# A change to a kernel

A Trainium2 kernel in raw Bass. Each change is traced through the code before it is run; then its result is given, and at the end why.

## The inputs

From the reference program:

~~~python
D_MODEL = 1024
BATCH = 1
SEQ = 512
DEPTH = 1
MEM_LEN = 256
CONV_CH = D_MODEL
CONV_K = 31
DIFF_HEADS = D_MODEL // 128
DIFF_HEAD_DIM = 64
DIFF_V_DIM = 2 * DIFF_HEAD_DIM
DIFF_WIDTH = DIFF_HEADS * DIFF_V_DIM
X_HEADS = 4
X_HEAD_DIM = D_MODEL // X_HEADS
X_WIDTH = X_HEADS * X_HEAD_DIM
N_BRANCH = 3
Q_BLOCK = 128
IN_SIZES = (
    2 * CONV_CH,
    CONV_CH,
    DIFF_WIDTH,
    DIFF_WIDTH,
    DIFF_WIDTH,
    DIFF_WIDTH,
    X_WIDTH,
    X_WIDTH,
    N_BRANCH * D_MODEL,
)
IN_COLS = sum(IN_SIZES)
IN_SPLITS = tuple(int(c) for c in np.cumsum(IN_SIZES)[:-1])
MIX_A = D_MODEL // 2
MIX_B = D_MODEL - MIX_A
CHUNK = 128
A_GROUPS = 4
A_GROUP_DIM = MIX_A // A_GROUPS
B_HEAD_DIM = 64
B_HEADS = MIX_B // B_HEAD_DIM
LORA_W = 64
LORA_A = 64
LORA_G = 160
RWKV_COLS = 3 * MIX_B + LORA_W + LORA_A + LORA_G
IN_COLS_2 = 2 * MIX_A + RWKV_COLS
FFN_HIDDEN = ((8 * D_MODEL + 3 * 256 - 1) // (3 * 256)) * 256
ALPHA = (2 * DEPTH) ** 0.25
LN_EPS = 1e-5
def setup_inputs(seed=0):
    out = dict(first_inputs(seed))
    for name, value in second_inputs(seed + 1).items():
        if name != "x":
            out[name + "_2"] = value
    return out
def setup_inputs(seed=0):
    import zlib
    import numpy as np
    out = dict(_drawn_inputs(seed))
    spreads = {}
    factors = {'mem_norm_g': 8.0,
     'conv_dw_b': 7.106,
     'conv_ln_g': 5.176,
     'conv_ln_b': 31.511,
     'diff_qn_g': 4.538,
     'diff_kn_g': 4.833,
     'lambda_q1': 3.237,
     'lambda_q2': 200.0,
     'diff_subln_g': 4.407,
     'x_qn_g': 8.0,
     'x_kn_g': 8.0,
     'emb_ln_b_2': 2.793,
     'b_ada_2': 4.839,
     'sg_ln_g_2': 29.589,
     'sg_ln_b_2': 64.0,
     'b_s_2': 7.138,
     'w_up_2': 8.0,
     'a0_2': 8.0,
     'a_up_2': 3.065,
     'k_k_2': 182.474,
     'k_a_2': 8.0,
     'r_k_2': 3.428,
     'lnx_g_2': 28.423,
     'lnx_b_2': 64.0,
     'ln1_b_2': 2.82,
     'ln2_b_2': 2.905}
    for name, (base, spread) in spreads.items():
        noise = np.random.default_rng([zlib.crc32(name.encode()), seed]).standard_normal(out[name].shape)
        drawn = base * np.exp(spread * noise) if base else spread * noise
        out[name] = __import__('jax').numpy.asarray(drawn.astype(out[name].dtype))
    for name, factor in factors.items():
        out[name] = (out[name] * factor).astype(out[name].dtype)
    return out
~~~

## The kernel

This version passes the check below. Parts that the changes do not touch are left out, as marked.

~~~python
import itertools
import math
import numpy as np
import concourse.bass as bass
from concourse import mybir
FP32 = mybir.dt.float32
FP32R = mybir.dt.float32r
ACT = mybir.ActivationFunctionType
ALU = mybir.AluOpType
AX = mybir.AxisListType.X
P = 128
D = 1024
S = 512
M = 256
KT = D // P
TT = S // P
MT = M // P
CONV_K = 31
PAD = CONV_K - 1
HEADS = 8
HALF = 64
X_HEADS = 4
X_DIM = D // X_HEADS
LAMBDA_INIT = 0.8 - 0.6 * math.exp(-0.3 * 0)
MIX = D // 2
FW = MIX // P
FFN = ((8 * D + 3 * 256 - 1) // (3 * 256)) * 256
FT = FFN // P
ALPHA = 2 ** 0.25
# ... lines 30 to 35 stand in the diff
RAW, SPLIT = 4, 3
LEAD = {1: 5, 2: 6}
DV_AT = {0: 0, 5: 1}
SHIFT_ORDER = (12, 13, 14, 0, 4, 1, 5, 8, 9, 2, 6, 10, 3, 7, 11)
OUT_FEEDS = (4, 8, 12)
HEAD_STEPS = {6: 1, 7: 3, 8: 2, 9: 2, 10: 2, 11: 2, 12: 2, 13: 2, 14: 2}
PE_HEAD_STEPS = HEAD_STEPS | {10: 0, 11: 4}
SEVENS = tuple(n for n in range(2, FT) if n % 3)
STEPS = ("B11", "T2", "T3", "T1", "T4", "B21", "B22")
HALVES = ("g0", "g1", "u0", "u1")
SUM_OF = {"T2": "S2", "T3": "S3", "T1": "S1", "B22": "S4"}
AHEAD = 4
GATES_AT = 17
ROW_SPOT = {"emb": "even", "ln1": "odd", "ln2": "even", "sg": "sg"}
Y_AT_STEP = {8: (0, 1), 9: (2,), 10: (3,), 11: (4,), 12: (5,), 13: (6,)}
COLUMN_VECTORS = [
    ("norm_g", D), ("mem_norm_g", D), ("conv_dw_b", D), ("conv_ln_g", D), ("conv_ln_b", D),
    ("diff_qn_g", HALF), ("diff_kn_g", HALF), ("diff_subln_g", P), ("x_qn_g", X_DIM), ("x_kn_g", X_DIM),
    ("emb_ln_g_2", D), ("emb_ln_b_2", D), ("mu_shift_2", 1824), ("w0_2", MIX), ("a0_2", MIX),
    ("k_k_2", MIX), ("k_a_2", MIX), ("r_k_2", MIX), ("lnx_g_2", MIX), ("lnx_b_2", MIX),
    ("ln1_g_2", D), ("ln1_b_2", D), ("b_ada_2", 6 * D), ("conv_dw", CONV_K * D),
]
COLUMN_AT = {}
_n = 0
for _name, _size in COLUMN_VECTORS:
    COLUMN_AT[_name] = _n
    _n += -(-_size // P)
N_COLUMNS = _n
W_IN_AT = {"conv_a": 0, "conv_b": 1024, "conv_gate": 2048, "dq": 3072, "dk": 4096, "dv": 5120,
           "d_gate": 6144, "xq": 7168, "x_gate": 8192, "merge": 9216}
GATE_OF = {0: 0, 1: 2, 2: 1}
KEY_PAIRS = {4: ((0, 0), (0, 1)), 5: ((0, 2), (0, 3)), 7: ((1, 0), (1, 1), (1, 2), (1, 3))}
MEMORY_AT = {1: 0, 2: 1, 3: 3}
MEMORY_LO = [(1, 24), (2, 8), (2, 24), (3, 8)]
def unit_plan():
    plan = []
    ada = [(("ada", v, k), "w_ada_2", "A", 0, v * D + k * P) for v in range(6) for k in range(KT)]
    def f(label, array, column):
        plan.append((label, array, "F", 0, column))
    def t(label, array, column):
        for pair in range(KT // 2):
            plan.append(((*label, pair), array, "T", 256 * pair, column))
    def a():
        if ada:
            plan.append(ada.pop(0))
    def project(branch, w):
        for d in range(KT + LEAD[branch]):
            if d >= LEAD[branch]:
                f(("proj", branch, d - LEAD[branch]), w, (d - LEAD[branch]) * P)
                a()
            if d < KT:
                f(("merge", branch, d), "w_in", W_IN_AT["merge"] + GATE_OF[branch] * D + d * P)
                a()
    for n in range(KT):
        f(("conv_b", n), "w_in", W_IN_AT["conv_b"] + n * P)
        f(("conv_a", n), "w_in", W_IN_AT["conv_a"] + n * P)
        for half, pair in KEY_PAIRS.get(n, ()):
            plan.append((("xk", half, pair), "w_mem_kv", "T", 256 * pair, half * 512))
        f(("conv_gate", n), "w_in", W_IN_AT["conv_gate"] + n * P)
        f(("merge", 0, n), "w_in", W_IN_AT["merge"] + GATE_OF[0] * D + n * P)
    for half in range(2):
        t(("xv", half), "w_mem_kv", D + half * 512)
    for n in range(4):
        f(("x_gate", n), "w_in", W_IN_AT["x_gate"] + n * P)
    for h in range(X_HEADS):
        for c in range(2):
            f(("xq", 2 * h + c), "w_in", W_IN_AT["xq"] + (2 * h + c) * P)
            if h:
                a()
        for c in range(2) if h > 1 else ():
            f(("x_gate", 2 * h + c), "w_in", W_IN_AT["x_gate"] + (2 * h + c) * P)
            a()
        for d in (range(KT - 2), range(KT - 2, KT))[h] if h < 2 else ():
            f(("proj", 0, d), "w_conv_proj", d * P)
            a()
    project(1, "w_x_proj")
    for h in range(HEADS):
        f(("dq", h), "w_in", W_IN_AT["dq"] + h * P)
        a()
        f(("dk", h), "w_in", W_IN_AT["dk"] + h * P)
# ... lines 116 to 133 left out
    for n in range(FT):
        plan.append((("ffn_out", n), "w_ffn_out_2", "O", n * P, 0))
    assert not ada
# ... lines 137 to 140 left out
TILES = {"xk": MT, "xv": MT, "dv": TT, "w_out": TT, "pv": TT, "w_out_2": TT, "ffn_out": TT}
# ... lines 142 to 144 left out
class Signal:
    def __init__(self, sem, step=1):
        self.sem, self.step, self.count, self.value, self.counting = sem, step, 0, {}, True
    def up(self, *key):
        self.count += self.step
        if self.counting:
            assert key not in self.value, key
            self.value[key] = self.count
        assert self.value[key] == self.count, key
        return self.sem, self.step
    def at(self, *key):
        return self.sem, self.value.get(key, 1) if self.counting else self.value[key]
    def again(self):
        self.count, self.counting = 0, False
class Chain:
    def __init__(self, sem):
        self.sem, self.count = sem, 0
    def up(self):
        self.count += 1
        return self.sem, 1
    def last(self):
        return self.sem, self.count
    def again(self):
        self.count = 0
class Place:
    def __init__(self, ap):
        self.ap, self.free = ap, None
    def take(self, engine, signal, *key):
        if self.free is not None:
            engine.wait_ge(*self.free[0].at(*self.free[1]))
        self.free = (signal, key)
        return self.ap
class Ring:
    def __init__(self, places):
        self.places, self.uses, self.of = places, 0, {}
    def take(self, engine, use, signal, *key):
        place = self.places[self.uses % len(self.places)]
        self.uses += 1
        assert self.of.get(use, place.ap) is place.ap, use
        self.of[use] = place.ap
        return place.take(engine, signal, *key)
    def __getitem__(self, use):
        return self.of.get(use, self.places[0].ap)
    def again(self):
        self.uses = 0
        for place in self.places:
            place.free = None
class Count:
    def __getattr__(self, name):
        return lambda *given, **named: self
class Map:
    def __init__(self, nc, at, end):
        self.nc, self.at, self.end = nc, at, end
    def __call__(self, name, shape, dtype=FP32):
        size = 4 * math.prod(shape[1:])
        size = -(-size // 32) * 32
        assert self.at + size <= self.end, (name, self.at + size - self.end)
        got = self.nc.alloc_sbuf_tensor_at(name, shape, dtype, offset=self.at)
        self.at += size
        return got
    def pair(self, name, shape):
        return self(name + "_hi", shape, FP32R), self(name + "_lo", shape, FP32R)
def view(t):
    return t.bitcast(FP32)
def interleave(*tasks):
    tasks = list(tasks)
    while tasks:
        for task in list(tasks):
            if next(task, tasks) is tasks:
                tasks.remove(task)
def build(nc, dram, out):
    plan = unit_plan()
    index = {entry[0]: n for n, entry in enumerate(plan)}
    weights_of = [n for n, entry in enumerate(plan) if entry[2] != "A"]
    by_half = {index[label, n]: (label, n) for n in range(1, FT) for label in ("ffn_g", "ffn_u")}
    fed = [u for u in weights_of if u not in by_half]
    in_turn = [u for u in fed if plan[u][0] not in EARLY]
    half_order = [(n, part) for n in range(1, FT) for part in parts_of(n)]
    last_half = SPLIT * 2
    half_turn = {entry: i - len(half_order) + 1 + last_half for i, entry in enumerate(half_order)}
    turn_of = {u: n for n, u in enumerate(in_turn)}
    by_pool = set(weights_of[SPLIT:turn_of[index["xq", 2]]])
    signals, chains, rings = [], [], []
    def signal(name, step=1):
        signals.append(Signal(nc.alloc_semaphore(name), step))
        return signals[-1]
    def chain(name):
        chains.append(Chain(nc.alloc_semaphore(name)))
        return chains[-1]
    def ring(aps):
        rings.append(Ring([Place(ap) for ap in aps]))
# ... lines 236 to 261 stand in the diff
    conv = here("conv_out", [P, KT, S])
    conv_gates = here("conv_gates", [P, KT, S])
    dve_junk = conv_gates[:, 0:2, :].rearrange("p k s -> p (k s)")
    here = Map(nc, B_AT, M_AT)
    branch = here.pair("branch", [P, KT, S])
    first = Map(nc, M_AT, END)
    silu_row = first("silu_row", [P, D])
    more = [first(f"scratch_more{n}", [P, S]) for n in range(3)]
    mean_of_32 = first("mean_of_32", [P, P])
    cross_at = first.at
    here = Map(nc, cross_at, END)
    u_pad = [here(f"conv_in{n}", [P, PAD + S]) for n in range(2)]
    here = Map(nc, cross_at, END)
    p_T = here.pair("p_T", [P, MT, S])
    mem_at = here.at
    mem_T = here.pair("mem_T", [P, KT, M])
    kx_at = here.at
    k_x = here.pair("k_x", [P, KT, M])
    vx_at = here.at
    v_x = here.pair("v_x", [P, MT, D])
    here = Map(nc, mem_at, kx_at)
    junk = here("junk", [P, D])
    here = Map(nc, mem_at, kx_at)
    q_x = [here.pair(f"q_x{n}", [P, 2, S]) for n in range(2)]
    here = Map(nc, kx_at, vx_at)
    x_in = [here(f"x_in{t}", [P, D]) for t in range(TT)]
    here = Map(nc, vx_at, END)
    mem_in = [here(f"mem_in{t}", [P, D]) for t in range(MT)]
    here = Map(nc, cross_at, END)
    distance = here("distance", [P, S])
    bias = [here(f"bias{n}", [P, S]) for n in range(2)]
    qd_at = here.at
    q_d, k_d = [None, None], [None, None]
    for n in range(2):
        q_d[n], k_d[n] = here.pair(f"q_d{n}", [P, S]), here.pair(f"k_d{n}", [P, S])
    a_T = here.pair("a_T", [P, TT, S])
    v_d = here.pair("v_d", [P, TT, 512])
    lam_in = here("lam_in", [P, 4, HALF])
    here = Map(nc, qd_at, END)
    late_gates = [here(f"late_gate{n}", [P, S]) for n in range(4)]
    second = Map(nc, M_AT, END)
    x_rows = [second(f"x_rows{t}", [P, D]) for t in range(TT)]
    const_at = second.at
    lora_in = second("lora_in", [P, S])
    gd_T = second("gd_T", [P, 2, S])
    lora_w = second("lora_w", [P, MIX])
    g_up = second("g_up", [P, 2, MIX])
    keep = second("keep", [P, S])
    mask = second("mask", [P, 2 * CHUNK])
    levels = second("levels", [P, 6, CHUNK])
    ident_2 = second("ident_2", [P, CHUNK], FP32R)
    Bw_at = second.at
    Bw = [second(f"Bw{n}", [P, S]) for n in range(2)]
    loose_at = second.at
    here = Map(nc, loose_at, END)
    u_T = here("u_T", [P, FW, S])
    v_sg = here.pair("v_sg", [P, MIX])
    w_s = here("w_s", [P, 4 * P])
    w_sp = here.pair("w_sp", [P, 4 * P])
    rows = [here(f"rows{n}", [P, S]) for n in range(4)]
    here = Map(nc, Bw_at, loose_at)
    wide_mask = here("wide_mask", [P, 2, P])
# ... lines 324 to 330 stand in the diff
    k_T = here("k_T", [P, FW, S])
    v_T = here("v_T", [P, FW, S])
    here, there = Map(nc, B_AT, M_AT), Map(nc, loose_at, END)
    work, tokens = [], []
    for n in range(2):
        LM0, LM1 = there(f"LM{n}a", [P, 2, TT, 3 * CHUNK]), here(f"LM{n}k", [P, 2, TT, 2 * CHUNK])
        V, Y, AL = here(f"V{n}", [P, 8, CHUNK]), here(f"Y{n}", [P, 8, CHUNK]), there(f"AL{n}", [P, 8, 2, CHUNK])
        work.append((LM0, LM1, AL[:, :, 1, :], Y, V, AL))
        tokens.append([(here if n else there)(f"tok{n}{c}", [P, TT, P]) for c in "kv"])
    state_at = there.at
    chunk_state = [(here(f"P_T{n}", [P, NC, CHUNK]), here(f"Z{n}", [P, NC, CHUNK])) for n in range(2)]
    there = Map(nc, state_at, END)
    f_sq, f_a, f_kk = ([scratch[n], None, scratch[n], None] for n in (2, 1, 6))
    f_sq[1], f_a[1], f_kk[1] = (there(f"f_{c}1", [P, S]) for c in ("sq", "a", "kk"))
    f_sq[3], f_a[3], f_kk[3] = scratch[7], here("f_a3", [P, S]), here("f_kk3", [P, S])
    here = Map(nc, H_AT, B_AT)
    y_b = here("y_b", [P, FW, 2, S], FP32R)
    here, there = Map(nc, Y_AT, H_AT), Map(nc, B_AT, M_AT)
    early_parts = {label: (here if n < 2 else there).pair(f"early_weight{n}", [P, UNIT]) for n, label in enumerate(EARLY)}
    here = Map(nc, H_AT, B_AT)
    h3_T = here.pair("h3_T", [P, KT, S])
    here = Map(nc, const_at, END)
# ... lines 353 to 366 stand in the diff
    ln_rows += [here(f"ln_rows{n}", [P, S]) for n in range(2, 4)]
    hidden = [Map(nc, at, at + 4 * S)(f"hidden{n}", [P, S]) for n, at in enumerate(hidden_at)]
    hidden_rest = [Map(nc, at, at + 4 * S)(f"hidden_rest{n}", [P, S], FP32R) for n, at in enumerate(hidden_at)]
    here = Map(nc, B_AT + 16384, M_AT)
    h3_full = here("h3_full", [P, KT, S])
    here = Map(nc, Y_AT, H_AT)
    full_sums = {name: here(f"full_sum_{name}", [P, KT // 2, M]) for name in ("S1", "S2", "S3")}
    full_sums["S4"] = full_sums["S1"]
    here = Map(nc, H_AT, B_AT)
    last_squares = here("last_squares", [P, D])
    there = Map(nc, sums_at, sums_end)
    hidden_hi_of = [there(f"hidden_hi{n}", [P, S], FP32R) for n in range(16)]
    hidden_hi_of += [here(f"hidden_hi{n}", [P, S], FP32R) for n in range(16, FT)]
    banks = [nc.alloc_psum_tensor(f"bank{n}", [P, 512], FP32) for n in range(8)]
    bank_places = [Place(bank[:, :]) for bank in banks]
    def bank_ring(numbers):
        rings.append(Ring([bank_places[n] for n in numbers]))
        return rings[-1]
    units, stats, side = bank_ring((0, 1, 2)), bank_ring((3,)), bank_ring((4, 5, 6, 7))
    feature_places = bank_ring((4, 5, 6, 7))
    row_places = bank_ring((4, 5, 6, 7, 3, 1, 2))
    mem_places, key_places = bank_ring((6, 7)), bank_ring((6, 7))
    value_places, square_places = bank_ring((0, 4, 1, 6)), bank_ring((5,))
    conv_places, silu_ring = ring([bank[:, :] for bank in banks[4:6]]), ring([bank[:, :] for bank in (banks[7], banks[5])])
    wide = bank_ring((0, 1, 2, 4, 5, 6, 7))
    seven_places = {part: bank_ring((n,)) for part, n in (("B11", 0), ("T2", 1), ("T3", 2), ("T1", 4), ("T4", 5))}
    whole_places = {"ffn_g": bank_ring((3,)), "ffn_u": bank_ring((6,))}
    gate_places = bank_ring((7,))
    half_places, last_places = bank_ring((0, 1, 2, 3)), bank_ring((3, 4, 5, 6, 7, 0, 1, 2))
    places = [Place(t[:, :]) for t in (*scratch, *more)]
    def place_ring(numbers, extra=()):
        rings.append(Ring([places[n] for n in numbers] + [Place(t[:, :]) for t in extra]))
        return rings[-1]
    conv_gate_ring, sq_ring, conv_r_ring = place_ring((0, 1)), place_ring((2, 3, 4, 6, 7)), place_ring((5,))
    norm_ring, norm_ring_q = place_ring((8, 9)), place_ring((8, 9))
    x_gate_ring, p_ring, merge_ring = place_ring((0, 1, 2, 3)), place_ring((4, 5, 6, 7)), place_ring((8, 9, 10, 0, 1))
    norm_ring_d, d_gate_ring, o_ring = place_ring((0, 1)), place_ring((2, 3)), place_ring((4,))
    last_merge_ring = place_ring((0, 1), late_gates)
    act_ring, modulated_ring = place_ring((0, 1)), place_ring((2, 3, 4))
    up_tiles, gate_half, third_sum = scratch[2:4], scratch[4][:, 0:M], scratch[4][:, M:S]
    first_copy, second_sum = scratch[7][:, 0:M], scratch[7][:, M:S]
    sg_ring = place_ring((0, 1, 2, 3))
    s_ring = place_ring((), (*scratch[5:8], *more))
    s_out_ring, product_ring = place_ring((), (scratch[7], scratch[6])), place_ring((), scratch[5:8])
    final_ring = place_ring((), (scratch[7], *scratch[0:4]))
# ... lines 412 to 418 stand in the diff
    gate_tiles = {2: scratch[0:2], 5: scratch[5:7]}
    def column(name, n=0):
        at = COLUMN_AT[name] + n
        return columns[:, at:at + 1]
    def vector_columns(name, n=KT):
        return columns[:, COLUMN_AT[name]:COLUMN_AT[name] + n]
    small_of, small_at = {}, [0]
    def spot(*key, n=1):
        if key not in small_of:
            assert small_at[0] + n <= 376
            small_of[key] = small[:, small_at[0]:small_at[0] + n]
            small_at[0] += n
        return small_of[key]
    EPS6, EPS5, EPSG, SHIFT = eps[:, 0:1], eps[:, 1:2], eps[:, 2:3], eps[:, 3:4]
    class Mix:
        def __init__(self, part):
            self.part = part
        def __getitem__(self, key):
            lanes, k, tokens = key
            return y_a[self.part][lanes, k, tokens] if k < FW else y_b[lanes, k - FW, self.part, tokens]
    def key_turned_bank(h, c):
        return key_places["xk turned", h][:, cut(c, M)]
    def head_rows(m):
        return slice((m % 2) * HALF, (m % 2 + 1) * HALF)
    def cut(n, size=P):
        return slice(n * size, (n + 1) * size)
    def grid(ap, c=P):
        return ap.rearrange("p (n c) -> p n c", c=c)
    def by_part(ap, part):
        return ap.rearrange("p (n two) c -> p two n c", two=2)[:, part]
    def spread(ap, n):
        return ap.rearrange("p (o c) -> p o c", o=1).broadcast_to([P, n, ap.shape[1]])
    def corner(part):
        return cut(part, CHUNK), cut(part, CHUNK)
    consts = signal("consts_ready")
    pool_own = chain("pool_own")
    act_own = chain("act_own")
    dve_own = chain("dve_own")
    columns_loaded = signal("columns_loaded", 16)
    raw_loaded = [signal(f"raw{n}_loaded", 16) for n in range(RAW)]
    weight_hi, weight_lo, ada_done = signal("weight_hi"), signal("weight_lo"), signal("ada_done")
    weight_lo_pool = signal("weight_lo_pool")
    product = signal("product")
    taken = {"act": signal("taken_act"), "dve": signal("taken_dve")}
    x_loaded = [signal(f"x{t}_loaded", 16) for t in range(TT)]
    mem_loaded = [signal(f"mem{t}_loaded", 16) for t in range(MT)]
    again_loaded = [signal(f"x_again{t}_loaded", 16) for t in range(TT)]
    c_loaded, lam_loaded = signal("c_loaded", 16), signal("lam_loaded", 16)
    ws_loaded, lora_loaded = signal("ws_loaded", 16), signal("lora_loaded", 16)
    rows_loaded = signal("rows_loaded", 16)
    stored, modulated, modulated_odd = signal("out_stored", 16), signal("modulated"), signal("modulated_odd")
    weight_scaled, last_mean = signal("weight_scaled"), signal("last_mean")
    silu_row_ready = signal("silu_row_ready")
    rooted, row_squared = signal("row_rooted"), signal("row_squared")
    turned, turned_hi, turned_lo = signal("turned"), signal("turned_hi"), signal("turned_lo")
    conv_tapped, conv_done = signal("conv_tapped"), signal("conv_done")
    conv_mean, conv_centred = signal("conv_mean"), signal("conv_centred")
    conv_parts, conv_parts_out = signal("conv_parts"), signal("conv_parts_out")
    conv_sq, conv_summed, conv_r = signal("conv_sq"), signal("conv_summed"), signal("conv_r")
    conv_normed, conv_silu, conv_gated = signal("conv_normed"), signal("conv_silu"), signal("conv_gated")
    branch_hi, branch_lo = signal("branch_hi"), signal("branch_lo")
    y_added, y_hi, y_lo = signal("y_added"), signal("y_hi"), signal("y_lo")
    norm_sq, norm_sum, norm_r = signal("norm_sq"), signal("norm_sum"), signal("norm_r")
    squares_added = signal("squares_added")
    norm_hi, norm_lo = signal("norm_hi"), signal("norm_lo")
    key_rooted, key_rows, key_turned = signal("key_rooted"), signal("key_rows"), signal("key_turned")
    v_hi, v_lo = signal("v_hi"), signal("v_lo")
    score, top, tops_ready = signal("score"), signal("top"), signal("tops_ready")
    expd, mixed = signal("expd"), signal("mixed")
    p_turned, p_hi, p_lo = signal("p_turned"), signal("p_hi"), signal("p_lo")
    value, o_sq, o_sum = signal("o_value"), signal("o_sq"), signal("o_sum")
    o_r, o_normed, o_gated = signal("o_r"), signal("o_normed"), signal("o_gated")
    lam_sum, lam_exp, bias_ready = signal("lam_sum"), signal("lam_exp"), signal("bias_ready")
    row_ready, row_stat, row_root = signal("row_ready"), signal("row_stat"), signal("row_root")
    fold_ready = signal("fold_ready")
    masks_ready, wsp_hi, wsp_lo, ws_kept = signal("masks_ready"), signal("wsp_hi"), signal("wsp_lo"), signal("ws_kept")
    sg_gelu, sg_hi, sg_lo = signal("sg_gelu"), signal("sg_hi"), signal("sg_lo")
    sg_mixed, sg_out, ya_hi, ya_lo = signal("sg_mixed"), signal("sg_out"), signal("ya_hi"), signal("ya_lo")
    shift_own, shift_done, lora_ready = signal("rwkv_own_token"), signal("rwkv_shifted"), signal("lora_ready")
    pe_f, act_f, dve_f = signal("feature_pe"), signal("feature_act"), signal("feature_dve")
# ... lines 499 to 512 left out
        progress.update(hi=0, lo=0, gains=0)
# ... lines 514 to 530 left out
    def given_back(u):
        label = plan[u][0]
        if label[0] in TILES and label[0] != "ffn_out" and label[-1] == KT // 2 - 1:
            return product.at(*label[:-1], "tile", TILES[label[0]] - 1)
        return product.at(*label)
    def weight_parts(u):
        return early_parts[plan[u][0]] if plan[u][0] in EARLY else parts[turn_of[u] % SPLIT]
    def last_in(slot):
        return half_order[slot - len(half_slots)]
    def feed_hi(act, count=1):
        for _ in range(count):
# ... lines 542 to 546 left out
            act.wait_ge(*(weight_scaled.at(u) if plan[u][0][0] == "ffn_out" else raw_loaded[u % RAW].at(u)))
# ... lines 548 to 551 left out
            elif plan[u][0][0] == "ffn_out" and plan[u][0][1] < SPLIT:
                act.wait_ge(*used.at(*last_in(2 * plan[u][0][1])))
                act.wait_ge(*used.at(*last_in(2 * plan[u][0][1] + 1)))
            elif plan[u][0] not in EARLY and turn_of[u] >= SPLIT:
                act.wait_ge(*given_back(in_turn[turn_of[u] - SPLIT]))
            act.activation(weight_parts(u)[0][:, :], raw[u % RAW][:, :], ACT.Copy).then_inc(*weight_hi.up(u))
    def lo_ready(u):
        return weight_lo_pool.at(u) if u in by_pool else weight_lo.at(u)
# ... lines 560 to 563 left out
    def feed_lo(dve, count=1):
        for _ in range(count):
            while progress["lo"] < len(plan):
# ... lines 567 to 570 left out
                slot = raw[u % RAW][:, :]
                if plan[u][2] == "A":
# ... lines 573 to 576 left out
                    dve.scalar_tensor_tensor(out=slot, in0=slot, scalar=1.0, in1=silu_row[:, :], op0=ALU.mult, op1=ALU.mult,
                                             accum_out=mod[:, v, k:k + 1]).then_inc(*ada_done.up(u))
                    continue
                if u + 1 < len(plan) and plan[u + 1][0][0] == "ffn_out":
# ... lines 581 to 584 left out
    def dve_scale(dve, u):
        dve.wait_ge(*raw_loaded[u % RAW].at(u))
        for half in range(2):
            dve.wait_ge(*gate_row.at(5, half))
            slot = raw[u % RAW][:, cut(half, 512)]
            done = dve.tensor_tensor(slot, slot, gate_tiles[5][half][:, :], ALU.mult)
# ... lines 591 to 616 left out
    def pool_program(pool):
# ... lines 618 to 655 left out
        pool.wait_ge(*ada_done.at(index["ada", 5, KT - 1]))
# ... lines 657 to 722 left out
    def feature_unit(pe, label, bank, rhs, width=S, mid=None, ready=None, mid_at=KT // 2):
        u = index[label]
        hi, lo = parts[turn_of[u] % SPLIT]
# ... lines 726 to 734 left out
    def first_units(pe, what, labels, rhs):
        use = [(unit_bank(pe, label), weight_parts(index[label])) for label in labels]
        for label in labels:
            pe.wait_ge(*lo_ready(index[label]))
# ... lines 739 to 754 left out
    def token_steps(pe, label, pair, out_banks, lhs, bank_of):
        u = index[(*label, pair)]
        hi, lo = parts[turn_of[u] % SPLIT]
# ... lines 758 to 771 left out
    def token_rows(pe, label, out_banks, lhs, turn):
        last = KT // 2 - 1
        for t in range(TT):
            for pair in range(1, last + 1):
                if t == 0:
                    pe.wait_ge(*lo_ready(index[(*label, pair)]))
                hi, lo = parts[turn_of[index[(*label, pair)]] % SPLIT]
# ... lines 779 to 809 left out
        for pair in range(KT // 2):
            pe_turn_pair(pe, what, tiles, g, pair)
    def pe_first_unit(pe, label):
        bank, (hi, lo) = unit_bank(pe, label), parts[turn_of[index[label]]]
# ... lines 814 to 818 left out
        for pair in range(KT // 2):
            pe_turn_pair(pe, "x", x_in, 1, pair)
            if pair == 0:
                pe.wait_ge(*lo_ready(index[label]))
# ... lines 823 to 880 left out
        for half, pair in KEY_PAIRS.get(n, ()):
# ... lines 882 to 1088 left out
        for pair in range(KT // 2):
# ... lines 1090 to 1216 left out
        pair = [wide.take(pe, ("GH", f, half), (act_c, dve_c)[half], f, "GH", half) for half in range(2)]
# ... lines 1218 to 1228 left out
        pair = [wide.take(pe, ("QP", f, part), dve_c, f, "Q", part) for part in range(2)]
# ... lines 1230 to 1239 left out
        pair = [wide.take(pe, ("ZY", f, part), act_c, f, "y0", part) for part in range(2)]
# ... lines 1241 to 1326 left out
        for pair in range(KT // 2 - 1):
# ... lines 1328 to 1378 left out
    def pe_ffn(pe):
# ... lines 1380 to 1388 left out
        def last_product(t, half, n):
            hi, lo = parts[turn_of[index["ffn_out", n]] % SPLIT]
            return mm3(pe, out_banks[t, half], (hidden_hi_of[n][:, cut(t)], hidden_rest[n][:, cut(t)]),
                       (hi[:, cut(half, 512)], lo[:, cut(half, 512)]), False, n == FT - 1)
        for n in range(FT - SPLIT):
            u = index["ffn_out", n]
            hi, lo = parts[turn_of[u] % SPLIT]
# ... lines 1396 to 1403 left out
            done.then_inc(*product.up("ffn_out", n))
        for n in range(FT - SPLIT, FT):
            pe.wait_ge(*lo_ready(index["ffn_out", n]))
            pe.wait_ge(*hidden_lo.at(n))
            for half in range(2):
                done = last_product(0, half, n)
                if n == FT - 1:
                    done.then_inc(*product.up("ffn_out", n, "tile", 0, half))
        for t in range(1, TT):
            for half in range(2):
                for n in range(FT - SPLIT, FT):
                    done = last_product(t, half, n)
                done.then_inc(*product.up("ffn_out", FT - 1, "tile", t, half))
# ... lines 1417 to 1509 left out
    def act_keys(act):
# ... lines 1511 to 1561 left out
        for n in range(KT):
# ... lines 1563 to 1565 left out
            if n in (0, 1, 3, 5):
                act_x_gate(act, (0, 1, 3, 5).index(n))
# ... lines 1568 to 1769 left out
    def act_first_out(act):
        act_y_hi(act, KT - 1)
        feed_hi(act, KT - SPLIT + 2)
# ... lines 1773 to 1778 left out
    def act_modulated(act, what, hi, n, g, features):
# ... lines 1780 to 1782 left out
        for k in features:
            gain, shift = fold[:, 2 * n, k:k + 1], fold[:, 2 * n + 1, k:k + 1]
# ... lines 1785 to 1959 left out
    def act_second_out(act):
        feed_hi(act, KT - SPLIT - len(OUT_FEEDS) + 2)
# ... lines 1962 to 1967 left out
    def part_source(n, part):
# ... lines 1969 to 1971 left out
        return raw[index[label, n] % RAW][:, cut(half, S)]
    def act_part(act, n, part):
        i = half_order.index((n, part))
        if part in weight_sums:
            act.wait_ge(*weight_summed.at(n, part))
        else:
            u = index["ffn_u" if part in ("B22", "u0", "u1") else "ffn_g", n]
# ... lines 1979 to 1998 left out
    def act_sevens(act, n):
        gate = act_ring.take(act, ("ffn", n), hidden_done, n)
        act.wait_ge(*used.at(n, "B11"))
        if n > SEVENS[0]:
            act.wait_ge(*seven_dve.at(SEVENS[SEVENS.index(n) - 1], "U2"))
# ... lines 2004 to 2114 left out
    def dve_taps(dve, n):
        def weight(j):
# ... lines 2117 to 2122 left out
        dve.tensor_scalar(o, u[:, 0:S], weight(0), column("conv_dw_b", n), ALU.mult, ALU.add).then_inc(*dve_own.up())
        for j in range(1, CONV_K):
            dve.wait_ge(*dve_own.last())
            done = fused(dve, o, u[:, j:j + S], weight(j), o, ALU.mult, ALU.add)
# ... lines 2127 to 2137 left out
            if (n, j) in MEMORY_LO:
                pair = MEMORY_LO.index((n, j))
# ... lines 2140 to 2184 left out
    def dve_cross(dve):
# ... lines 2186 to 2203 left out
        def query_full(h):
            dve.wait_ge(*norm_r.at("xq", h))
            for c in (1, 0):
                fused(dve, norm_ring_q["xq", h, c], units["xq", 2 * h + c], x_gain[:, c:c + 1], norm_ring_q["xq", h, 0], ALU.mult,
# ... lines 2208 to 2217 left out
        dve.tensor_scalar(x_gain[:, :], vector_columns("x_qn_g", 2), X_DIM ** -0.5, None, ALU.mult).then_inc(*dve_own.up())
# ... lines 2219 to 2420 left out
    def dve_fold(dve):
        dve.wait_ge(*ada_done.at(index["ada", 5, KT - 1]))
# ... lines 2423 to 2428 left out
        for n, (gain, shift, shift_v) in enumerate((("emb_ln_g_2", "emb_ln_b_2", 0), ("ln1_g_2", "ln1_b_2", 3))):
            fused(dve, fold[:, 2 * n, :], mod[:, shift_v + 1, :], 1.0, vector_columns(gain), ALU.add, ALU.mult).then_inc(
                *dve_own.up())
            fused(dve, fold[:, 2 * n + 1, :], mod[:, shift_v + 1, :], 1.0, vector_columns(shift), ALU.add, ALU.mult).then_inc(
                *dve_own.up())
        dve.wait_ge(*dve_own.last())
        dve.tensor_tensor(fold[:, 1, :], fold[:, 1, :], mod[:, 0, :], ALU.add).then_inc(*dve_own.up())
        dve.tensor_tensor(fold[:, 3, :], fold[:, 3, :], mod[:, 3, :], ALU.add).then_inc(*fold_ready.up())
    def dve_first_out(dve):
# ... lines 2438 to 2450 left out
        feed_lo(dve, KT // 2 - SPLIT + 2)
        dve_rows(dve, "emb", h2_T, lambda t: residual(t, 1))
    def dve_modulated(dve, what, pair, g, k):
        full = modulated_full(what, g, k)
        if what == "ln1" and k % 2 == 0:
            odd = k + 1
            dve.wait_ge(*turned_hi.at(what, g, odd))
            dve.tensor_scalar(modulated_full(what, g, odd), turned_bank(what, g, odd), fold[:, 2, odd:odd + 1],
                              fold[:, 3, odd:odd + 1], ALU.mult, ALU.add).then_inc(*modulated_odd.up(g, odd))
# ... lines 2460 to 2537 left out
        dve.tensor_tensor(f_logw[:, :], f_total[:, :], f_logw[:, :], ALU.subtract).then_inc(*dve_f.up(f, "before"))
# ... lines 2539 to 2680 left out
    def dve_second_out(dve):
# ... lines 2682 to 2691 left out
        feed_lo(dve, KT // 2 - SPLIT + 2)
# ... lines 2693 to 2716 left out
    def dve_weight_sum(dve, n, name):
        if n not in SEVENS:
            return
        b11, b21, b12, b22 = (raw[index[label, n] % RAW][:, cut(half, S)] for label in ("ffn_g", "ffn_u") for half in range(2))
        a, b = {"T1": (b12, b11), "T3": (b22, b12), "T2": (b22, weight_sums["T1"][:, :]), "T4": (b21, weight_sums["T2"][:, :])}[name]
        for label in ("ffn_g", "ffn_u"):
            u = index[label, n]
# ... lines 2724 to 2726 left out
        if n > SEVENS[0]:
            dve.wait_ge(*part_lo.at(SEVENS[SEVENS.index(n) - 1], name))
# ... lines 2729 to 2751 left out
    def dve_sevens(dve, n):
# ... lines 2753 to 2775 left out
        if n > SEVENS[0]:
            dve.wait_ge(*seven_act.at(SEVENS[SEVENS.index(n) - 1], "C21"))
# ... lines 2778 to 2795 left out
    def dve_ffn(dve):
# ... lines 2797 to 2807 left out
        for n in range(1, FT):
            if n == FT - 1:
                dve_scale(dve, index["ffn_out", 0])
# ... lines 2811 to 2828 left out
    def dve_last_residual(dve, t, half):
        rows_half, sums = x_rows[t][:, cut(half, 512)], spot(ROW_SPOT["ln2"], t, "stats", n=12)
        dve.wait_ge(*product.at("ffn_out", FT - 1, "tile", t, half))
# ... lines 2832 to 2871 left out
def pack_weights(inputs):
    plan = unit_plan()
    packed = np.zeros((len(plan), P, UNIT), np.float32)
    for n, (_, array, kind, row, col) in enumerate(plan):
# ... lines 2876 to 2879 left out
        elif kind == "T":
            packed[n] = w[row:row + 256, col:col + 512].reshape(2, P, 512).transpose(1, 0, 2).reshape(P, UNIT)
# ... lines 2882 to 2892 left out
        at = COLUMN_AT[name]
# ... lines 2894 to 2921 left out
~~~

## The check

Each version is built for the chip and then run in the instruction-level simulator with its race detector on. The run must end, and the outputs must be finite and agree with the reference within bounds. A version can fail by a data race, a semaphore race, a deadlock, NaN or inf, wrong values, a read of memory that it has not written, or a refusal by the build. The simulator fills memory that was never written with NaN and refuses most reads of bytes that still belong to an earlier tile.

## Change 1, to the kernel above

~~~diff
--- before.py
+++ after.py
@@ -30,6 +30,7 @@
 CHUNK = 64
 NC = S // CHUNK
 UNIT = 1024
+OFFSET = 64
 MASKED = -1e30
 LOG2_SHIFT = 20
 LN_EXP = "natural_log_exp_and_others"
@@ -236,26 +237,31 @@
         return rings[-1]
     usable = Map(nc, (nc.sbuf_base + 31) // 32 * 32, nc.sbuf_usable_end)
     raw = [usable(f"raw{n}", [P, UNIT]) for n in range(RAW)]
+    eps = usable("eps", [P, 4])
+    x_gain = usable("x_gain", [P, 2])
+    fold = usable("fold", [P, 4, KT])
+    parts_at = usable.at
     parts = [usable.pair(f"weight{n}", [P, UNIT]) for n in range(SPLIT)]
+    usable.at += OFFSET
+    here = Map(nc, parts_at + OFFSET, usable.at)
+    half_weights = [here.pair(f"half_weight{n}", [P, UNIT]) for n in range(SPLIT)]
     scratch = [usable(f"scratch{n}", [P, S]) for n in range(8)]
     ident = usable("ident", [P, P])
     ones_all = usable("ones_all", [P, P])
     ones_head = usable("ones_head", [P, P])
     columns = usable("columns", [P, N_COLUMNS])
-    eps = usable("eps", [P, 4])
     small = usable("small", [P, 376])
     mod = usable("mod", [P, 6, KT])
-    fold = usable("fold", [P, 4, KT])
     one_minus_ka = usable("one_minus_ka", [P, FW])
-    x_gain = usable("x_gain", [P, 2])
     lam = usable("lam", [P, 8])
     Y_AT = usable.at
-    H_AT = Y_AT + 16384
+    H_AT = Y_AT + 16384 + OFFSET
     B_AT = H_AT + 32768
     M_AT = B_AT + 32768
     END = nc.sbuf_usable_end
     here = Map(nc, Y_AT, H_AT)
     y_T = here("y_T", [P, KT, S])
+    assert parts_at % 512 == H_AT % 512
     here = Map(nc, H_AT, B_AT)
     h_T = here.pair("h_T", [P, KT, S])
     here = Map(nc, B_AT, M_AT)
@@ -324,7 +330,7 @@
     wide_levels = here("wide_levels", [P, 6, P])
     here = Map(nc, B_AT, M_AT)
     h2_T = here.pair("h2_T", [P, KT, S])
-    here = Map(nc, Y_AT, H_AT)
+    here = Map(nc, Y_AT + OFFSET, H_AT)
     y_a = here.pair("y_a", [P, FW, S])
     here = Map(nc, H_AT, B_AT)
     AR = here("AR", [P, FW, 2, S])
@@ -353,14 +359,16 @@
     sums_at, sums = here.at, {name: here.pair(f"sum_{name}", [P, KT // 2, M]) for name in ("S2", "S3", "S1", "S4")}
     sums_end = here.at
     weight_sums = {name: here(f"weight_sum_{name}", [P, S]) for name in ("T1", "T2", "T3", "T4")}
+    here.at += OFFSET
     last_part = here.pair("last_part", [P, S])
+    here.at += OFFSET
     ln_rows = [here(f"ln_rows{n}", [P, S]) for n in range(2)]
     hidden_at = []
     here = Map(nc, B_AT, M_AT)
     for n in range(16):
         hidden_at.append(here.at)
         here.at += 4 * S
-    here = Map(nc, Y_AT, H_AT)
+    here = Map(nc, Y_AT + OFFSET, H_AT)
     for n in range(16, FT):
         hidden_at.append(here.at)
         here.at += 4 * S
@@ -412,7 +420,7 @@
     firsts, lasts = slice(0, M), slice(M, S)
     half_slots = []
     for n in range(SPLIT):
-        slot = parts[(turn_of[index["ffn_out", 0]] + n) % SPLIT]
+        slot = half_weights[(turn_of[index["ffn_out", 0]] + n) % SPLIT]
         half_slots += [tuple(t[:, half * S:(half + 1) * S] for t in slot) for half in range(2)]
     half_slots.append(tuple(t[:, :] for t in last_part))
     f_logw, f_wall, f_total, s_sq = scratch[0], scratch[3], scratch[5], scratch[4:6]
~~~

### Trace

1. The hunks, in the diff's order.
   - A constant `OFFSET = 64` (bytes) is added.
   - `eps`, `x_gain` and `fold` move in front of `parts`. `parts_at` records where `parts` begins, and 64 bytes are left behind it.
   - `half_weights`, three pairs of `[P, UNIT]`, are laid over `parts`, 64 bytes later.
   - `H_AT` moves by 64 more, and an assert ties `parts_at` to `H_AT` modulo 512.
   - `y_a` starts at `Y_AT + OFFSET`.
   - `last_part` and `ln_rows` each move by a further 64.
   - `hidden_at` for 16..21 starts at `Y_AT + OFFSET`.
   - `half_slots` takes its slices from `half_weights` instead of `parts`.
   - No semaphore, wait, PSUM bank or instruction changes.

2. Does the assert hold? `raw` is 4*4096 = 16384 bytes. `eps` and `x_gain` take 32 each and `fold` 128, so `parts_at` = base + 16576, which is 192 modulo 512 past the base.
   - The fixed tiles total 16384 + 24576 (`parts`) + 16384 (`scratch`) + 1536 (`ident`, `ones_*`) + 1696 (`columns`, 418 words rounded up) + 1504 + 192 + 128 + 4*32 = 62528.
   - With the 64-byte gap, `Y_AT` = base + 62592 and `H_AT` = base + 62592 + 16448 = base + 79040, which is also 192 modulo 512. The assert holds for any base.

3. Is there space? `M_AT` = base + 79040 + 65536 = base + 144576.
   - The largest printed map above it is the cross one: 4096 + 6144 + 512 + 8192 + 16384 + 16384 + 16384 = 68096, ending at base + 212672.
   - The Trainium skill gives about 208 KiB = 212992 usable bytes, so 320 bytes remain less the base. The base is not printed, so the limit is not settled exactly, but growth is only 128 bytes.
   - The `const_at` map needs 16384 + 32768 + 8192 + 4096 + 4096 + 128 = 65664, which is less. No refusal follows.

4. Do the `Y_AT` maps fit? `y_a` needs 16384 in `H_AT - Y_AT - 64` = 16384, exact. `hidden_at` 16..21 need 12288 and fit. `early_weight0` and `early_weight1` still start at `Y_AT` and need 16384 of 16448.
   - `y_a_hi` now spans bytes 64..8256, so its last 64 bytes fall on `early_weight1_hi`. Could that weight still be live? The two `Y_AT` early weights feed the first units of a stage (step 6), while `y_a` is that stage's later mixer result. The printed lines show no conflict, although the waits of the `y_a` writers are left out.

5. Now the overlay. Relative to `parts_at`, `parts[s]` has hi at 8192s..8192s+4096 and lo at 8192s+4096..8192s+8192.
   - `half_weights[s]` has hi at 8192s+64..8192s+4160 and lo at 8192s+4160..8192s+8256.
   - The second-half lo slice therefore covers 8192s+6208..8192s+8256. Its last 64 bytes are the first 64 bytes of `parts[s+1]` hi, for s = 0 and 1. For s = 2 they are the reserved gap.
   - A slot formerly shared bytes with one `parts` entry. Now an odd slot may share them with two.
   - The wait that guards the reuse is unchanged: for `ffn_out` n below 3, `act.wait_ge(*used.at(*last_in(2 * plan[u][0][1])))` and the same with `+ 1`. It names slots 2n and 2n+1 only. Is the neighbour's odd slot covered? That depends on `turn_of[index["ffn_out", 0]] % SPLIT`.

6. That turn is the number of non-A, non-half, non-`EARLY` units ahead of `ffn_out` 0.
   - Printed: the first loop gives 32 + 8 key pairs = 40, `xv` 8, `x_gate` 8, `xq` 8, `proj 0` 8, `project(1)` 16, together 88.
   - Part of the plan is left out. The size of the rest follows from shapes: `dq`, `dk`, `d_gate` 24, `dv` 8, the third branch 16, `w_out` 8, then `pv` 4, the u columns 4, 15 blocks of 1824 columns (`SHIFT_ORDER` has 15), `w_out_2` 8, `ffn_g` 0 and `ffn_u` 0. That is 89 more, so 177.
   - `EARLY` is not printed. `feed_hi(act, KT - SPLIT + 2)` and `feed_hi(act, KT - SPLIT - len(OUT_FEEDS) + 2)` each feed two units beyond the output weights, and `early_parts` puts two at `Y_AT` and the others at `B_AT`. Four early units fit all of these.
   - The turn is then 177 - 4 = 173, and 173 % 3 = 2. Only a remainder of 0 would give `ffn_out` 0 no lower neighbour.

7. With remainder 2, `half_slots` 0 and 1 lie in `half_weights[2]`, 2 and 3 in `half_weights[0]`, 4 and 5 in `half_weights[1]`; slot 6 is `last_part`. `ffn_out` 0, 1, 2 go to `parts[2]`, `parts[0]`, `parts[1]`.
   - `ffn_out` 0 hi occupies 16384..20480. Slot 5's lo slice is 8192+6208..8192+8256 = 14400..16448. They share bytes 16384..16448, which is 16 fp32 columns of every partition.

8. When is slot 5 last used? `len(half_slots)` is 7, so `last_in(slot)` is `half_order[slot - 7]`. FT is 22, and n = 21 is not in `SEVENS` (21 % 3 == 0), so its four halves close the order, in slots 3, 4, 5, 6.
   - Slot 5 is `half_order[-2]`, the third half of n = 21. Slots 0 and 1 are `half_order[-7]` and `half_order[-6]`, parts of n = 20.
   - The waits for `ffn_out` 0 are thus met while slot 5 still has a PE read ahead of it. The overwriting line is `act.activation(weight_parts(u)[0][:, :], ...)`.

9. Could another wait order it? The other printed wait of that copy is `weight_scaled.at(u)`. DVE runs `dve_scale(dve, index["ffn_out", 0])` at `if n == FT - 1`, inside the n = 21 trip, and that needs `raw_loaded` and `gate_row`, nothing about slot 5.
   - The caller of `feed_hi` in the gated stage is left out. A later PE wait there could supply an order, but no printed line does, and the slot 0 and 1 waits would be idle if ACT had already passed the end of n = 21.
   - Engines synchronize only through semaphores, as the Trainium skill says. So the ACT write of `ffn_out` 0 hi is unordered with PE's read of slot 5 lo.

10. The remaining slots. `ffn_out` 1 at `parts[0]` touches only slots 2 and 3, which it waits for. `ffn_out` 2 at `parts[1]` also touches slot 3's tail, used before slots 4 and 5 in half order, so its later waits cover PE's read there. At the start, `half_order[0]` has turn 0 - 123 + 7 = -116, which is slot 3, whose tail lies in `parts[1]`, last held by turn 172. Its opening waits in `act_part` are left out, so nothing is concluded.

11. Forecast: allocation most likely succeeds. The first failure expected is a data race on the 64 bytes shared by `weight2_hi` and `half_weight1_lo`, between the ACT copy of `ffn_out` 0 and the last use of slot 5. Stale or damaged weights would be only its later effect. The remaining doubt is the unprinted `EARLY`, the plan lines and the feed position.

Verdict before the run: it fails with a data race (chance of passing: 15 in 100).

### Result

The version failed with a data race.

~~~text
RaceCondition: Single-core race (core 0)
READ(half_weight1_lo_65) without proper synchronization with prior op WRITE(weight2_hi_60) which is Activation instruction #1030, but this READ is only synchronized with Activation instructions through #1026.
Prior Instruction I-3433 : ACT Activation wait:S[part_used]>=118 out=[dt.float32r@weight2_hi_60_set:[[1024, 128], [1, 1024]]] in=[dt.float32@raw3_52_set:[[1024, 128], [1, 1024]], 0, 1, 0] func=ActivationFunctionType.Copy  update:S[weight_hi]++1
Current Instruction I-17203 :  PE Matmult out=[dt.float32@bank6_set:[[512, 128], [1, 512]]] in=[dt.float32r@h3_T_hi_202_set+1536:[[4096, 128], [1, 512]], dt.float32r@half_weight1_lo_65_set+896:[[1024, 128], [1, 128]]] start_tensor_calc=False stop_tensor_calc=False tile_size=(128, 128) tile_position=(0, 0)  update:S[part_used]++1
~~~

## Trying a fix

Steps 7 to 9 found it: the ACT copy of `ffn_out` 0 into `weight2_hi` waits for `part_used` 118; PE's `half_weight1_lo` read at +896 is slot 5 and raises the count to 122. The copy must also await the lower neighbour's odd slot.

~~~diff
--- before.py
+++ after.py
@@ -559,4 +559,5 @@
                 act.wait_ge(*yb_lo.at(FW - 1))
             elif plan[u][0][0] == "ffn_out" and plan[u][0][1] < SPLIT:
+                act.wait_ge(*used.at(*last_in((2 * plan[u][0][1] - 1) % (2 * SPLIT))))
                 act.wait_ge(*used.at(*last_in(2 * plan[u][0][1])))
                 act.wait_ge(*used.at(*last_in(2 * plan[u][0][1] + 1)))
~~~

For `ffn_out` 0, 1 and 2 the added slot is 5, 1 and 3, so only the first copy waits longer, until 122. The risk is a deadlock. The message shows PE's read, which carries that increment, synchronized with ACT only through #1026, before #1030, so it should not need the delayed copy. Layout and space stay unchanged. A hidden later overlap remains possible, but passing is likely. Chance of passing: 87 in 100.

The patched version passed the check.

The run confirms that the slot 5 wait closes the race and brings no deadlock; the patched version was not run on a chip. The patch cures the fault and keeps the shifted layout. It gives up an overlap: ACT's copy of `ffn_out` 0, and all that ACT issues behind it, now waits for count 122. The added waits for `ffn_out` 1 and 2 name slots already awaited, so they add no order.

## Why change 1 failed

The rule, from the message and the Trainium skill, is that engines are ordered only by semaphores: a copy into a reused buffer must be ordered, by its own wait or by a chain of waits, after the last use of every slot that shares a byte with it. In the passing kernel each pair of slots lay exactly on one `parts` entry, so the waits on slots 2n and 2n+1 covered every shared byte. The chip has no such order either, so ACT could overwrite lo weights before PE reads them (not run).

The trace in hindsight. Steps 7 to 9 decided it, and their overlap and the missing order against PE's read of slot 5 hold.

Recounted: the 62528 fixed bytes, the 68096 map, the 88 printed units, 123 halves and the 14400..16448 tail all stand. The other 89 units rest in part on left-out lines and cannot all be recounted here.

Step 6 guessed four `EARLY` units; `weight2_hi` together with the 118 wait confirms remainder 2, not the count itself. Step 9 left open a later wait in unprinted callers; the message rules one out. The build ran, so step 3's open space limit is settled. Step 4's `early_weight1_hi` overlap and step 10's opening waits rested on left-out lines; the patched version keeps both overlaps and raises no report.

To carry over. When a buffer is laid over a ring of others at a shifted offset, list for each ring entry every slice it now touches, including its neighbour's tail, and check that the reuse is ordered after the last use of each of them. One wait can cover them all only if it implies every one of those uses.
